# A change to a kernel

A Trainium2 kernel in raw Bass. Each change is traced through the code before it is run; then its result is given, and at the end why.

## The inputs

From the reference program:

~~~python
D_MODEL = 1024
BATCH = 1
SEQ = 512
DEPTH = 1
HEAD_DIM = 64
A_HEADS = 8
DIL_PATTERNS = ((128, 1), (512, 4), (2048, 16))
DIL_BLOCK = 128
B_HEADS = 8
B_KV_HEADS = 2
B_GROUP = B_HEADS // B_KV_HEADS
CMP_LEN = 32
CMP_STRIDE = 16
CMP_HIDDEN = 128
SEL_BLOCK = 64
SEL_TOPN = 16
SEL_Q_CHUNK = 64
CMP_OVERLAP = (1.0, 2.0, 2.0, 2.0, 1.0)
WIN_LEN = 512
WIN_BLOCK = 128
N_BRANCH = 3
REL_BUCKETS = 32
REL_MAX_DIST = 2048
N_HEADS_TOTAL = A_HEADS + B_HEADS
FFN_HIDDEN = ((-(-8 * D_MODEL // 3)) + 255) // 256 * 256
RMS_EPS = 1e-6
A_WIDTH = A_HEADS * HEAD_DIM
B_WIDTH = B_HEADS * HEAD_DIM
KV_WIDTH = B_KV_HEADS * HEAD_DIM
GATE_WIDTH = B_HEADS * N_BRANCH
IN_SPLITS = (A_WIDTH, A_WIDTH, A_WIDTH, B_WIDTH, KV_WIDTH, KV_WIDTH, KV_WIDTH, KV_WIDTH, KV_WIDTH, KV_WIDTH, GATE_WIDTH)
IN_WIDTH = sum(IN_SPLITS)
SCALE = HEAD_DIM ** -0.5
DEPTH_2 = 2
GRID_W = 64
CTX_LEN = 256
AXIS_DIM = HEAD_DIM // 2
ROPE_THETA = 10000.0
EPS = 1e-6
Q_BLOCK = 128
N_MOD = 6
GLA_HEADS = 4
def setup_inputs(seed=0):
    out = dict(first_inputs(seed))
    for name, value in second_inputs(seed + 1).items():
        if name != "x":
            out[name + "_2"] = value
    return out
def setup_inputs(seed=0):
    import zlib
    import numpy as np
    out = dict(_drawn_inputs(seed))
    spreads = {}
    factors = {'norm1_g': 4.904,
     'rel_bias': 3.523,
     'cmp_k_b1': 8.0,
     'cmp_v_b1': 5.941,
     'norm2_g': 3.127,
     'norm_mix_2': 5.705,
     'norm_ffn_2': 3.452,
     'gla_gate_b_2': 4.685,
     'gla_out_norm_2': 8.0,
     'att_q_norm_2': 8.0,
     'att_k_norm_2': 8.0,
     'swa_sink_2': 8.0,
     'swa_q_norm_2': 8.0,
     'swa_k_norm_2': 8.0,
     'router_group_b_2': 7.654,
     'router_expert_b_2': 7.583}
    for name, (base, spread) in spreads.items():
        noise = np.random.default_rng([zlib.crc32(name.encode()), seed]).standard_normal(out[name].shape)
        drawn = base * np.exp(spread * noise) if base else spread * noise
        out[name] = jnp.asarray(drawn.astype(out[name].dtype))
    for name, factor in factors.items():
        out[name] = (out[name] * factor).astype(out[name].dtype)
    return out
~~~

## The kernel

This version passes the check below. Parts that the changes do not touch are left out, as marked.

~~~python
from contextlib import ExitStack
import itertools
import numpy as np
import concourse.bass as bass
from concourse import mybir
F32 = mybir.dt.float32
U8, U32, I32 = mybir.dt.uint8, mybir.dt.uint32, mybir.dt.int32
ALU = mybir.AluOpType
ACT = mybir.ActivationFunctionType
AXX = mybir.AxisListType.X
P = 128
D = 1024
# ... lines 13 to 45 left out
def shape_constants():
# ... lines 47 to 54 left out
    count = (d <= 128).astype(int) + (d % 4 == 0) + (d % 16 == 0)
    hot[BUCKETS, 0] = np.where((d >= 0) & (count > 0), np.log(np.maximum(count, 1)), NEG)
# ... lines 57 to 100 left out
class Banks:
    def __init__(self, k, owners, first=0, count=8, lane=0):
        self.k, self.owners, self.first, self.count = k, owners, first, count
# ... lines 104 to 106 left out
    def bank(self, u):
        return self.k.ps[:, self.first + u % self.count, :]
    def may_fill(self, pe, u):
        if u >= self.count:
            self.taken(pe, u - self.count)
    def taken(self, eng, v):
        o = self.owners[v]
        eng.wait_ge(self.taken_sems[o].sem, self.base[o] + self.owners[:v + 1].count(o))
# ... lines 115 to 149 left out
def alternate(n):
    return ["act" if i % 2 else "dve" for i in range(n)]
class Ring:
    def __init__(self, k):
        self.k, self.loads, self.next = k, [], 0
        self.landed_at, self.count = [], [0] * SLOTS
        self.early, self.behind = set(), {}
    def plan(self, parts):
        r = len(self.loads) % SLOTS
        self.count[r] += 16 * len(parts)
        self.landed_at.append(self.count[r])
        self.loads.append(parts)
        return len(self.loads) - 1
    def slot(self, n):
        return self.k.ring[:, n % SLOTS, :]
    def await_landed(self, pe, n):
        pe.wait_ge(self.k.landed[n % SLOTS], self.landed_at[n])
    def released(self, ins):
        ins.then_inc(self.k.weights_used, 1)
    def fill(self, sp):
        sp.wait_ge(self.k.x_landed_in[ST - 2], 16)
        for n, parts in enumerate(self.loads):
            if parts is None:
                continue
            if isinstance(parts, ExpertLoads):
                parts.fill(sp)
                continue
            if n in self.early:
                continue
            if n >= SLOTS:
                sp.wait_ge(self.k.weights_used, n - SLOTS + 1)
            if n in self.behind:
                self.behind[n].await_first_rows(sp)
            self.load(sp, n)
    def load(self, sp, n):
        for place, src in self.loads[n]:
            sp.dma_start(place(self.slot(n)), src).then_inc(self.k.landed[n % SLOTS], 16)
    def lend(self, loads):
        self.loads += [loads] + [None] * (SLOTS - 1)
        self.landed_at += [0] * SLOTS
        return len(self.loads) - SLOTS
def plan_columns(k, w, k0, kn, c0, cn):
    src = w[k0 * P:(k0 + kn) * P, c0:c0 + cn].rearrange("(c p) n -> p c n", p=P)
    return k.rg.plan([(lambda s: s[:, 0:kn * cn].rearrange("p (c n) -> p c n", c=kn), src)])
class Linear(Stage):
    def __init__(self, k, lhs, nk, w, width, tiles, take, owners=None, rows=P, norm=None):
        super().__init__(k)
        self.lhs, self.tiles, self.take_fn, self.nk, self.rows = lhs, tiles, take, nk, rows
        self.blocks = []
        for c0 in range(0, width, 512):
            cn = min(512, width - c0)
            slots = [(k0, min(4, nk - k0), plan_columns(k, w, k0, min(4, nk - k0), c0, cn)) for k0 in range(0, nk, 4)]
            self.blocks.append((c0, cn, slots))
        n = len(self.blocks) * len(tiles)
        self.banks = Banks(k, owners or alternate(n))
        done = lambda eng, i: self.banks.taken(eng, n - len(tiles) + i)
        self.norm = norm(done) if callable(norm) else norm and TileNorm(k, norm, done, 0 if n == 8 else 4)
        self.stores = callable(norm)
    def gpsimd(self, pool, ch):
        if self.stores:
            self.norm.gpsimd(pool)
    def tensor(self, pe):
        k, u0 = self.k, 0
        for c0, cn, slots in self.blocks[:-1] if self.norm else self.blocks:
            for si, (k0, kn, n) in enumerate(slots):
                k.rg.await_landed(pe, n)
                w = k.rg.slot(n)[:, 0:kn * cn].rearrange("p (c n) -> p c n", c=kn)
                for i, t in enumerate(self.tiles):
                    if si == 0:
                        self.banks.may_fill(pe, u0 + i)
                    for c in range(kn):
                        last = pe.matmul(self.banks.bank(u0 + i)[0:self.rows, 0:cn], self.lhs(k0 + c, t), w[:, c, :],
                                         start=(k0 + c == 0), stop=(k0 + c == self.nk - 1))
                    if si == len(slots) - 1 and i < len(self.tiles) - 1:
                        self.banks.filled(last)
                if si == len(slots) - 1:
                    self.banks.filled(last)
                    pe.drain().then_inc(k.weights_used, 1)
                else:
                    k.rg.released(last)
# ... lines 230 to 235 stand in the diff
        c0, cn, slots = self.blocks[-1]
        for i, t in enumerate(self.tiles):
            self.banks.may_fill(pe, u0 + i)
            for k0, kn, n in slots:
                k.rg.await_landed(pe, n)
                w = k.rg.slot(n)[:, 0:kn * cn].rearrange("p (c n) -> p c n", c=kn)
                for c in range(kn):
                    last = pe.matmul(self.banks.bank(u0 + i)[:, 0:cn], self.lhs(k0 + c, t), w[:, c, :],
                                     start=(k0 + c == 0), stop=(k0 + c == self.nk - 1))
                if i == len(self.tiles) - 1 and n != slots[-1][2]:
                    k.rg.released(last)
            self.banks.filled(last)
            if i == len(self.tiles) - 2 and len(self.norm.pairs) == 3:
                self.norm.turn(pe, 0)
        pe.drain().then_inc(k.weights_used, 1)
    def _take(self, eng, name, ch):
        u = 0
        for c0, cn, _ in self.blocks:
            for i, t in enumerate(self.tiles):
                if self.banks.owners[u] == name:
                    self.banks.await_full(eng, u)
                    self.banks.take(u, self.take_fn(eng, name, ch, t, c0, cn, self.banks.bank(u)[:, 0:cn]))
                    if self.norm and c0 == self.blocks[-1][0] and i:
                        self.norm.tile(eng, ch, i - 1)
                        if i == len(self.tiles) - 1 and len(self.norm.pairs) == 3:
                            self.norm.take(eng, name, 0)
                u += 1
    def vector(self, dve, ch):
        self._take(dve, "dve", ch)
        if self.norm:
            self.norm.tile(dve, ch, len(self.tiles) - 1)
            self.norm.vector(dve, ch)
    def scalar(self, act, ch):
        self._take(act, "act", ch)
        if self.norm:
            self.norm.scalar(act, ch)
def copy(eng, name, out, src, scale=None):
    if name == "act":
        return eng.activation(out, src, ACT.Copy, scale=1.0 if scale is None else scale)
    if scale is None:
        return eng.tensor_copy(out, src)
    return eng.tensor_scalar(out, src, scale, None, ALU.mult)
class Norm(Stage):
    def __init__(self, k, sets, banks=8):
        super().__init__(k)
        self.sets = sets
        self.tiles = [t for ts, _, _ in sets for t in ts]
        self.units = [(i, c) for i in range(len(sets)) for c in range(DK)]
        self.banks = Banks(k, alternate(len(self.units)), 0, banks)
        self.sq = k.norm_squares.reserve(len(self.tiles))
        self.rt = k.norm_roots.reserve(1)
        self.hn = k.norm_rows.reserve(len(self.tiles))
    def scalar(self, act, ch):
        k = self.k
        for i, t in enumerate(self.tiles):
            act.activation(k.HN[:, t, :], k.X[:, t, :], ACT.Square,
                           accum_out=k.ss[:, t:t + 1]).then_inc(k.norm_squares.sem, 1)
        act.wait_ge(k.norm_mean.sem, self.mean + 1)
        t0, t1 = self.tiles[0], self.tiles[-1] + 1
        act.activation(k.ss2[:, t0:t1], k.ss2[:, t0:t1], ACT.Sqrt).then_inc(k.norm_roots.sem, 1)
        self._take(act, "act")
    def vector(self, dve, ch):
        k = self.k
        t0, t1 = self.tiles[0], self.tiles[-1] + 1
        dve.wait_ge(k.norm_squares.sem, self.sq + len(self.tiles))
        dve.tensor_scalar(k.ss2[:, t0:t1], k.ss[:, t0:t1], 1.0 / D, EPS, ALU.mult, ALU.add).then_inc(k.norm_mean.sem, 1)
        dve.wait_ge(k.norm_roots.sem, self.rt + 1)
        ch.step(dve.reciprocal(k.rstd[:, t0:t1], k.ss2[:, t0:t1]))
        ch.wait()
        for i, t in enumerate(self.tiles):
            dve.tensor_scalar(k.HN[:, t, :], k.X[:, t, :], k.rstd[:, t:t + 1], None, ALU.mult).then_inc(k.norm_rows.sem, 1)
        self._take(dve, "dve")
    def tensor(self, pe):
        k = self.k
        for u, (i, c) in enumerate(self.units):
            ts = self.sets[i][0]
            if c == 0:
                pe.wait_ge(k.norm_rows.sem, self.hn + self.tiles.index(ts[-1]) + 1)
            self.banks.may_fill(pe, u)
            for j, t in enumerate(ts):
# ... lines 316 to 333 left out
def norm_stage(k, sets, banks=8):
# ... lines 335 to 337 left out
class TileNorm(Stage):
    def __init__(self, k, sets, ready, first, hn=None):
        super().__init__(k)
        self.sets, self.ready = sets, ready
        self.tiles = [t for ts, _, _ in sets for t in ts]
        self.hn = k.HN if hn is None else hn
        self.pairs = [t for ts, _, _ in sets for t in ts[::2]]
        self.units = [(i, t, c) for i, x in enumerate(sets) for t in x[0][::2] for c in range(0, DK, 2)]
        self.banks = Banks(k, alternate(len(self.units)), first, 4, lane=2)
        n = len(self.tiles)
        self.squares, self.roots, self.rows = k.norm_squares.reserve(n), k.norm_roots.reserve(n), k.norm_rows.reserve(n)
    def scalar(self, act, ch):
        for i in range(len(self.tiles)):
            if i == len(self.tiles) - 1 and len(self.pairs) == 3:
                self.take(act, "act", 0)
            self.square(act, i)
        for p in range(len(self.pairs) == 3, len(self.pairs)):
# ... lines 355 to 367 left out
    def vector(self, dve, ch):
        for p in range(len(self.pairs) == 3, len(self.pairs)):
            self.take(dve, "dve", p)
    def tensor(self, pe):
        for p in range(len(self.pairs) == 3, len(self.pairs)):
# ... lines 373 to 401 left out
class SoloNorm(TileNorm):
    def __init__(self, k, sets, ready, first):
        Stage.__init__(self, k)
        self.ready, self.hn = ready, k.HN
        self.tiles = [t for ts, _, _ in sets for t in ts]
        self.scales = [(gain, shift) for ts, gain, shift in sets for _ in ts]
        n = len(self.tiles)
        self.banks = Banks(k, alternate(2 * n), first, 4, lane=2)
# ... lines 410 to 434 left out
    def taken(self, pe, i):
        self.banks.taken(pe, 2 * i)
        self.banks.taken(pe, 2 * i + 1)
class RowAndTileNorm:
    def __init__(self, k, sets, gain, hn, done, ctx_landed, away, late):
# ... lines 440 to 447 left out
        self.norm = TileNorm(k, sets, ready, 0, hn)
        self.pairs = self.norm.pairs
# ... lines 450 to 499 left out
        self.banks = Banks(k, alternate(len(units)))
    def tensor(self, pe):
        for u, (src, rows, tiles, dst, scale) in enumerate(self.units):
# ... lines 503 to 507 left out
        for u, (src, rows, tiles, dst, scale) in enumerate(self.units):
# ... lines 509 to 515 left out
class PairAttention(Stage):
    def __init__(self, k, packs, width, probs, off_t, sbufs, tbanks, recips, loads=None, side=None):
# ... lines 518 to 558 left out
        self.add = k.packs_added.reserve(sum(not pk["first"] for pk in packs))
        self.extra, x = {}, 0
        for pi, pk in enumerate(packs):
            if not pk["first"]:
# ... lines 563 to 590 left out
        return u.get("tiles") or [(ui, 0, u["n"])]
# ... lines 592 to 604 left out
    def tensor(self, pe):
        k, N = self.k, len(self.units)
        for i in range(N + 3):
# ... lines 608 to 654 left out
                for a in range(self.packs[pi]["tiles"]):
                    last = pe.transpose(self.t.bank(r)[:, a * P:(a + 1) * P], self.recips[:, a * P:(a + 1) * P], k.ident[:, :])
                self.t.filled(last)
            if 0 <= j < N:
                pi, ui, u = self.units[j]
                for c, h, b0, bn in self.chunks[j]:
                    self.t.taken(pe, c)
# ... lines 662 to 695 left out
                    m = 2 * self.packs[pi]["tiles"]
# ... lines 697 to 706 left out
                act.activation(self.raw(pi), self.split(pi, self.O(self.packs[pi]["tiles"] * P)),
                               ACT.Copy).then_inc(k.out_taken.sem, 1)
# ... lines 709 to 723 left out
    def vector(self, dve, ch):
# ... lines 725 to 728 left out
        for i in range(N + 4):
# ... lines 730 to 762 left out
                    m = self.packs[pi]["tiles"]
# ... lines 764 to 774 left out
            if pi is not None:
# ... lines 776 to 780 left out
                self.t.take(r, dve.tensor_tensor(raw, self.split(pi, self.t.bank(r)[:, 0:pk["tiles"] * P]), raw, ALU.mult))
                self.t.taken(dve, r)
# ... lines 783 to 787 left out
                m = 2 * pk["tiles"]
# ... lines 789 to 803 left out
                shape = (P, pk["tiles"], 2, 64)
# ... lines 805 to 833 left out
def keep_awake(pe, k, bank, n):
    for _ in range(n):
        pe.matmul(k.ps[:, bank, 0:P], k.ident[:, :], k.ident[:, :], start=True, stop=True)
class Load(Stage):
    def __init__(self, k, pairs):
        super().__init__(k)
        self.pairs = pairs
        self.base = k.small_landed.reserve(16 * len(pairs))
    def gpsimd(self, pool, ch):
        for dst, src in self.pairs:
            pool.dma_start(dst, src).then_inc(self.k.small_landed.sem, 16)
        pool.wait_ge(self.k.small_landed.sem, self.base + 16 * len(self.pairs))
# ... lines 846 to 862 left out
class ModSums:
    ROUNDS = [(l, r) for l in range(2) for r in range(3)]
    HOOKS = 20
    def __init__(self, k, A, dram, bank, slots, acc, biases):
        self.k, self.A, self.dram, self.bank, self.slots, self.acc, self.biases = k, A, dram, bank, slots, acc, biases
# ... lines 868 to 872 left out
        self.turned, self.taken = k.mods_turned.reserve(n), k.mods_taken.reserve(n)
# ... lines 874 to 898 left out
    def tensor(self, pe, h):
        k = self.k
        for i, last in enumerate(self.last):
            acc = self.acc[i % 2]
            if h == last + 1:
                pe.wait_ge(k.mods_used.sem, self.used + DK * (i + 1))
                if i:
                    pe.wait_ge(k.mods_taken.sem, self.taken + i)
# ... lines 907 to 916 left out
    def vector(self, dve, ch, h):
# ... lines 918 to 935 left out
        for i, last in enumerate(self.last):
# ... lines 937 to 945 left out
            if h == last + 2:
# ... lines 947 to 950 left out
                if r == 2:
                    dve.wait_ge(k.mods_taken.sem, self.taken + i + 1)
# ... lines 953 to 967 left out
class Start(Stage):
    def __init__(self, k, x, sets, pairs):
        super().__init__(k)
        self.x, self.pairs = x, pairs
        self.small = k.small_landed.reserve(16 * len(pairs))
# ... lines 973 to 977 left out
        self.norm = TileNorm(k, sets, ready, 0)
    def small_landed(self, eng):
        eng.wait_ge(self.k.small_landed.sem, self.small + 16 * len(self.pairs))
    def gpsimd(self, pool, ch):
        for dst, src in self.pairs:
# ... lines 983 to 1006 left out
        self.banks = Banks(k, ["dve"] * 4, 6, 2, lane=1)
# ... lines 1008 to 1027 left out
class Compress(Stage):
# ... lines 1029 to 1075 left out
    def taken(self, dve):
        k = self.k
        dve.wait_ge(k.psum_full.sem, self.kc_full + 1)
        dve.tensor_copy(k.kcmp[:, :], k.ps[:, 4, 0:NCMP])
        dve.wait_ge(k.psum_full.sem, self.kc_full + 2)
        dve.tensor_copy(k.vcmp[0:NCMP, :], k.ps[0:NCMP, 5, 0:2 * HD])
# ... lines 1082 to 1088 left out
class InProjection(Stage):
    READY, INSIDE, END = 2, (3, 4), 5
    def __init__(self, k, w, blocks, load, compress):
# ... lines 1092 to 1101 left out
        self.banks = Banks(k, owners, 0, 4, lane=1)
        self.gated = k.step_done.reserve(1)
        self.early = None
    def gpsimd(self, pool, ch):
        self.early.prefetch(pool)
# ... lines 1107 to 1150 left out
    def vector(self, dve, ch):
        k = self.k
        for u, x in enumerate(self.units):
            self._take(dve, "dve", u)
            if u == self.last_of(self.READY):
                dve.wait_ge(k.small_landed.sem, self.load.base + 16 * len(self.load.pairs))
                self.banks.taken(dve, 0)
                self.banks.taken(dve, 1)
# ... lines 1159 to 1165 left out
            if x[0] == self.END and u == self.last_of(self.END) - 2:
                self.compress.taken(dve)
# ... lines 1168 to 1189 left out
        for tiles, c0, heads, groups in self.parts[i:i + 1]:
# ... lines 1191 to 1231 left out
class EvenIn(Stage):
    ORDER = ([4, 5, 0, 1, 2, 3], [5, 4, 3, 2, 1, 0])
    AFTER = {-1: 2, 0: 1, 1: 1, 2: 1, 3: 2, 4: 1, 5: 2}
    def __init__(self, k, w, heads, pairs):
        super().__init__(k)
        self.heads, self.pairs = heads, pairs
# ... lines 1238 to 1252 left out
        keys += [("pair", i) for i in range(len(pairs))]
# ... lines 1254 to 1312 left out
    def gate_products(self, pe):
        k = self.k
        self.lin.taken(pe, 1)
# ... lines 1316 to 1337 left out
    def scores(self, pe, lv):
        k = self.k
        if lv < 0:
            self.lin.taken(pe, 9)
# ... lines 1342 to 1370 left out
    def state(self, pe, i):
        k = self.k
        self.gla.taken(pe, self.at["turn", 5])
        for d in range(2):
            t, u = self.ORDER[d][i], self.at["state", i, d]
            self.gla.may_fill(pe, u)
            self.lin.taken(pe, self.columns_of(2, t))
# ... lines 1378 to 1382 left out
    def output(self, pe, t):
        k = self.k
        self.lin.taken(pe, self.columns_of(2, t))
        self.gla.taken(pe, self.at["score", 6, NT - 1])
        pe.wait_ge(k.gla_qk.sem, self.qpart + 8)
        before = [self.ORDER[d].index(t) for d in range(2)]
        inter = [d for d in range(2) if before[d]]
        for d in inter:
            self.gla.taken(pe, self.at["state", before[d] - 1, d])
# ... lines 1392 to 1406 left out
    def turn_heads(self, pe):
        k = self.k
        pe.wait_ge(k.gla_heads.sem, self.normed + 1)
        for i, (src, dst, ts, scale) in enumerate(self.pairs):
# ... lines 1411 to 1415 left out
    def head_copies(self, act, which):
        for i in which:
            src, dst, ts, scale = self.pairs[i]
# ... lines 1419 to 1494 left out
    def vector(self, dve, ch):
# ... lines 1496 to 1508 left out
        for b in range(2):
            self.lin.taken(dve, self.columns_of(b, NT - 1))
# ... lines 1511 to 1545 left out
    def queries(self, dve, lv):
        k = self.k
        if lv == 0:
            self.lin.taken(dve, 9)
# ... lines 1550 to 1552 left out
    def score_copies(self, dve, lv):
        k = self.k
        for v in range(NT):
# ... lines 1556 to 1562 left out
            else:
                if v == 0:
                    self.gla.taken(dve, u - 1)
# ... lines 1566 to 1581 left out
    def state_sums(self, dve, ch, i):
        k = self.k
        for d in range(2):
# ... lines 1585 to 1589 left out
            self.gla.taken(dve, self.at["state", i - 1, d])
# ... lines 1591 to 1594 left out
    def squares(self, dve, ch, ts):
        k = self.k
        for t in ts:
            self.gla.taken(dve, self.at["out", t, 1])
# ... lines 1599 to 1603 left out
    def results(self, dve, ch):
# ... lines 1605 to 1611 left out
        for t in range(NT):
            self.lin.taken(dve, self.columns_of(3, t))
# ... lines 1614 to 1620 left out
    def gpsimd(self, pool, ch):
        k = self.k
        self.lin.taken(pool, 9)
# ... lines 1624 to 1629 left out
class Loading(Stage):
    def __init__(self, k, pairs):
        super().__init__(k)
        self.pairs = pairs
        self.base = k.gate_rows.reserve(16 * len(pairs))
    def gpsimd(self, pool, ch):
        for dst, src in self.pairs:
            pool.dma_start(dst, src).then_inc(self.k.gate_rows.sem, 16)
    def vector(self, dve, ch):
        dve.wait_ge(self.k.gate_rows.sem, self.base + 16 * len(self.pairs))
class Router(Stage):
    def __init__(self, k, l, tiles, rows):
        super().__init__(k)
        self.l, self.tiles, self.rows_out = l, tiles, rows
        self.lots = [(a, min(a + ST, len(tiles))) for a in range(0, len(tiles), ST)]
        self.banks = Banks(k, ["act", "dve"][:len(self.lots)] + ["dve"])
# ... lines 1646 to 1658 left out
    def tensor(self, pe):
# ... lines 1660 to 1668 left out
        for u, (a, b) in enumerate(self.lots):
            self.banks.taken(pe, u)
# ... lines 1671 to 1681 left out
    def scalar(self, act, ch):
        k, n = self.k, len(self.tiles)
        def rows_of(i):
# ... lines 1685 to 1688 left out
            self.rows.taken(act, 2 * i + 1)
# ... lines 1690 to 1703 left out
    def vector(self, dve, ch):
# ... lines 1705 to 1720 left out
        self.banks.taken(dve, u)
# ... lines 1722 to 1760 left out
class Dispatch(Stage):
# ... lines 1762 to 1764 left out
        self.banks = Banks(k, ["dve"] * 3)
        self.hot = k.step_done.reserve(2)
        self.ready = k.lists_ready.reserve(1)
    def tensor(self, pe):
# ... lines 1769 to 1771 left out
        both = mo.either[:, 0:n, :].rearrange("p n e -> p (n e)")
        self.banks.filled(pe.matmul(self.banks.bank(0)[:, 0:16 * n], mo.before, both, start=True, stop=True))
        self.banks.filled(pe.matmul(self.banks.bank(1)[:, 0:16 * n], mo.ones, both, start=True, stop=True))
        keep_awake(pe, k, 3, 36)
# ... lines 1776 to 1780 left out
    def vector(self, dve, ch):
# ... lines 1782 to 1792 left out
        either, rank, before, tmp = (x[:, 0:n, :] for x in (mo.either, mo.rank, mo.prior, mo.tmp))
# ... lines 1794 to 1805 left out
        self.banks.take(1, dve.tensor_tensor(mo.count, total[:, n - 1, :], before[:, n - 1, :], ALU.add))
        self.banks.taken(dve, 1)
        do(dve.tensor_scalar(mo.count, mo.count, 1.0 / HALF, None, ALU.mult))
        count_of(mo.halves, mo.count, NEXP, 2 * n - 1, ALU.is_gt)
# ... lines 1810 to 1814 left out
        do(dve.tensor_tensor_scan(mo.first, mo.ones[:, 0:NEXP], mo.late, 0.0, ALU.mult, ALU.max))
        do(dve.tensor_tensor(mo.end, mo.end, mo.first, ALU.add))
        do(dve.tensor_tensor(mo.first, mo.end, mo.halves, ALU.subtract))
        do(dve.scalar_tensor_tensor(rank, over_tokens(mo.first), float(HALF), rank, ALU.mult, ALU.add))
# ... lines 1819 to 1825 left out
        pairs = mo.pair_hot[:, 0:2 * n, 0:m]
        ch.step(dve.tensor_tensor(pairs, mo.iota[:, 0:m].unsqueeze(1).to_broadcast((P, 2 * n, m)),
# ... lines 1828 to 1831 left out
        for i in range(2):
            half = pairs[:, n * i:n * i + n, :]
# ... lines 1834 to 1844 left out
        count_of(mo.count, mo.last, NEXP, m - 1, ALU.is_ge)
        dve.tensor_copy(k.last_pair[:, :], mo.count)
# ... lines 1847 to 1850 left out
class ExpertLoads:
    def __init__(self, k, l, A, router, dispatch, gu_full, y_full):
# ... lines 1853 to 1859 left out
        self.early = []
    def fill(self, sp):
# ... lines 1862 to 1882 left out
        if self.early:
# ... lines 1884 to 1886 left out
        for n in self.early:
# ... lines 1888 to 1900 left out
class Experts(Stage):
    def __init__(self, k, l, A, router, dispatch, rows, y):
        super().__init__(k)
        self.m, self.rows, self.y, self.router = dispatch.m, rows, y, router
        self.gated = len(router.tiles) == ST
        m = self.m
        def per_tile(name):
            return k.moe_sems[name].sem, k.moe_sems[name].reserve(m)
        def copies(tallies):
            return [(tallies[n].sem, tallies[n].reserve(m)) for n in ("scalar", "vector")]
        self.gu_act, self.gu_dve = copies(k.gu_copied)
        self.down_act, self.down_dve = copies(k.down_copied)
        self.x_transposed, self.x_out_act, self.x_out_dve = per_tile("x_transposed"), per_tile("x_out_act"), per_tile("x_out_dve")
        self.gu_full, self.silu_ready, self.hid_ready = per_tile("gu_full"), per_tile("silu_ready"), per_tile("hid_ready")
        self.hid_transposed, self.hid_out = per_tile("hid_transposed"), per_tile("hid_out")
        self.y_full, self.y_out_act, self.y_out_dve = per_tile("y_full"), per_tile("y_out_act"), per_tile("y_out_dve")
        self.w = ExpertLoads(k, l, A, router, dispatch, self.gu_full, self.y_full)
        self.x_landed = [(k.x_landed[p].sem, k.x_landed[p].reserve(16 * ((m + 1 - p) // 2))) for p in range(2)]
        self.y_stored = [(k.y_stored[p].sem, k.y_stored[p].reserve(16 * ((m + 1 - p) // 2))) for p in range(2)]
    @staticmethod
    def after(eng, s, tiles):
        eng.wait_ge(s[0], s[1] + tiles)
    def run(self, eng, prologue, step, epilogue):
        prologue()
        for t in range(self.m):
            step(t // 2, t % 2, t == self.m - 1)
        epilogue(self.m // 2, self.m % 2)
    def tensor(self, pe):
        k, w, m = self.k, self.w, self.m
        ps, mo = k.ps, k.mo
        low, high = slice(0, HALF), slice(HALF, P)
        def x_transposes(t):
            p = t % 2
            pe.wait_ge(self.x_landed[p][0], self.x_landed[p][1] + 16 * (t // 2) + 16)
            for c in range(DK):
                last = pe.transpose(ps[:, 2 + c // 4, (c % 4) * P:(c % 4 + 1) * P], mo.xg[:, p, c * P:(c + 1) * P], k.ident[:, :])
            last.then_inc(self.x_transposed[0], 1)
        def down(t, e):
            p = t % 2
            self.after(pe, self.down_act, t + 1)
            self.after(pe, self.down_dve, t + 1)
            self.after(pe, self.hid_out, t + 1)
            if t:
                if not self.gated:
                    self.after(pe, self.y_out_act, t)
                self.after(pe, self.y_out_dve, t)
            for hf in range(2):
                for c in range(2):
                    at = 1024 * c + 512 * hf
                    pe.matmul(ps[low, 5 + hf, :], mo.hidT[:, p, c, low], w.columns(e, 2, at), start=(c == 0), stop=(c == 1))
                    last = pe.matmul(ps[high, 5 + hf, :], mo.hidT[:, p, c, high], mo.wd[:, p, at:at + 512],
                                     start=(c == 0), stop=(c == 1))
            last.then_inc(self.y_full[0], 1)
        keep_awake(pe, k, 7, 17 if m > 16 else 30)
        x_transposes(0)
        e = w.expert_of(pe, 0)
        before = None
        for t in range(m):
            p = t % 2
            self.after(pe, self.gu_act, t + 1)
            self.after(pe, self.gu_dve, t + 1)
            self.after(pe, self.x_out_act, t + 1)
            self.after(pe, self.x_out_dve, t + 1)
            if t >= 2:
                self.after(pe, self.hid_ready, t - 1)
            for c in range(DK):
                j, at = c // 4, 512 * (c % 4)
                pe.matmul(ps[low, p, :], mo.xT[:, p, c, low], w.columns(e, j, at), start=(c == 0), stop=(c == DK - 1))
                last = pe.matmul(ps[high, p, :], mo.xT[:, p, c, high], mo.wgu[:, p, j, at:at + 512],
                                 start=(c == 0), stop=(c == DK - 1))
            last.then_inc(self.gu_full[0], 1)
            after = w.expert_of(pe, 2 * t + 2) if t + 1 < m else None
            if t:
                down(t - 1, before)
            else:
                x_transposes(1)
            before, e = e, after
            self.after(pe, self.hid_ready, t + 1)
            for c in range(2):
                last = pe.transpose(ps[:, 4 + 3 * p, c * P:(c + 1) * P], mo.hid[:, p, c * P:(c + 1) * P], k.ident[:, :])
            last.then_inc(self.hid_transposed[0], 1)
            if t + 2 < m:
# ... lines 1983 to 1988 stand in the diff
        if not (isinstance(b, int) and b == 0):
            eng.wait_ge(self.y_stored[p][0], self.y_stored[p][1] + 16 * b)
    def scalar(self, act, ch):
        k, mo, ps = self.k, self.k.mo, self.k.ps
        def x_out(b, p):
            self.after(act, self.x_transposed, 2 * b + p + 1)
            act.activation(mo.xT[:, p, 0:4, :].rearrange("p c n -> p (c n)"), ps[:, 2, :], ACT.Copy).then_inc(self.x_out_act[0], 1)
        def y_out(b, p):
            if self.gated:
                return
            self.after(act, self.y_full, 2 * b + p + 1)
            self.y_buffer_free(act, b, p)
            act.activation(mo.ysb[:, p, 0:512], ps[:, 5, :], ACT.Copy).then_inc(self.y_out_act[0], 1)
        def y_store(b, p):
            t = 2 * b + p
            if not self.gated:
                self.after(act, self.y_out_act, t + 1)
            self.after(act, self.y_out_dve, t + 1)
            to = self.y[bass.ds(t, 1)].rearrange("o p n -> p (o n)")
            act.dma_start(to, mo.ysb[:, p, :]).then_inc(self.y_stored[p][0], 16)
        w, second = self.w, [None] * self.m
        def gate_up_copy(t):
            second[t] = w.expert_of(act, 2 * t + 1)
            if t >= 2:
                self.after(act, self.gu_full, t - 1)
            w.await_gate_up(act, second[t])
            act.activation(mo.wgu[:, t % 2, 1, :], w.columns(second[t], 1, 0, SLOT), ACT.Copy).then_inc(self.gu_act[0], 1)
        def down_copy(t):
            if t >= 2:
                self.after(act, self.y_full, t - 1)
            w.await_down(act, second[t])
            act.activation(mo.wd[:, t % 2, 1024:SLOT], w.columns(second[t], 2, 1024, 1024), ACT.Copy).then_inc(self.down_act[0], 1)
        def step(b, p, final):
            t = 2 * b + p
            peeled = isinstance(t, int)
            if not final:
                gate_up_copy(t + 1)
            self.after(act, self.gu_full, t + 1)
            if not (peeled and t < 2):
                self.after(act, self.hid_ready, t - 1)
            act.activation(mo.silu[:, p, :], ps[:, p, 0:EXH], ACT.Silu).then_inc(self.silu_ready[0], 1)
            first = peeled and t == 0
            if first:
                x_out(0, 1)
            else:
                y_out(b - (p == 0), 1 - p)
            self.after(act, self.hid_transposed, t + 1)
            act.activation(mo.hidT[:, p].rearrange("p c n -> p (c n)"), ps[:, 4 + 3 * p, 0:EXH], ACT.Copy).then_inc(self.hid_out[0], 1)
            if t + 2 < self.m:
                x_out(b + 1, p)
            if not first:
                y_store(b - (p == 0), 1 - p)
            down_copy(t)
        def first():
            self.router.await_rows(act)
            gate_up_copy(0)
            x_out(0, 0)
        def epilogue(b, p):
            y_out(b - (p == 0), 1 - p)
            y_store(b - (p == 0), 1 - p)
            for q in range(2):
                act.wait_ge(self.y_stored[q][0], self.y_stored[q][1] + 16 * ((self.m + 1 - q) // 2))
        self.run(act, first, step, epilogue)
    def vector(self, dve, ch):
        k, mo, ps = self.k, self.k.mo, self.k.ps
        def x_out(b, p):
            self.after(dve, self.x_transposed, 2 * b + p + 1)
            dve.tensor_copy(mo.xT[:, p, 4:8, :].rearrange("p c n -> p (c n)"), ps[:, 3, :]).then_inc(self.x_out_dve[0], 1)
        def y_out(b, p):
            self.after(dve, self.y_full, 2 * b + p + 1)
            self.y_buffer_free(dve, b, p)
            if self.gated:
                both = ps[:, 5:7, :].rearrange("p b n -> p (b n)")
                dve.tensor_tensor(mo.ysb[:, p, :], both, k.gatebc[:, 0, :], ALU.mult).then_inc(self.y_out_dve[0], 1)
            else:
                dve.tensor_copy(mo.ysb[:, p, 512:1024], ps[:, 6, :]).then_inc(self.y_out_dve[0], 1)
        w, second = self.w, [None] * self.m
        def gate_up_copy(t):
            second[t] = w.expert_of(dve, 2 * t + 1)
            if t >= 2:
# ... lines 2069 to 2076 left out
        def first():
# ... lines 2078 to 2097 left out
        self.run(dve, first, step, lambda b, p: y_out(b - (p == 0), 1 - p))
# ... lines 2099 to 2112 left out
        self.tiles, self.y, self.out = tiles, y, out
# ... lines 2114 to 2138 left out
class CombineProject(Stage):
    BUFFERS = 4
    def __init__(self, k, y, w, gains, norm, first_load, late_loads, rope, qT, kT, scale, early):
# ... lines 2142 to 2144 left out
        self.norm = SoloNorm(k, norm, lambda eng, i: eng.wait_ge(k.both_done.sem, self.done + i + 1), 0)
# ... lines 2146 to 2151 left out
        for _ in range(SLOTS):
# ... lines 2153 to 2155 left out
            if r >= 3:
                early.append(loads[c0, k0])
            if c0 == OK_:
                k.rg.behind[loads[c0, k0]] = self
        k.rg.early.update(early)
        self.query_slots = [[loads[OQ + 512 * b, k0] for k0 in (0, 4)] for b in range(2)]
        self.key_slots = [loads[OK_, k0] for k0 in (0, 4)]
        self.banks = Banks(k, ["act"] * (2 * ST + NT), 4, 4)
# ... lines 2164 to 2189 left out
    def tensor(self, pe):
        k = self.k
        keep_awake(pe, k, 7, 62)
# ... lines 2193 to 2213 left out
    def unit(self, pe, u, t, slots, cn):
        k = self.k
        self.norm.taken(pe, t)
# ... lines 2217 to 2224 left out
    def turn_queries(self, pe, b):
        k, z = self.k, self.k.Zb(OD_W)
        pe.wait_ge(k.heads_normed.sem, self.normed + b + 1)
        for i in (NT - 2, NT - 1):
            self.norm.taken(pe, i)
# ... lines 2230 to 2243 left out
        norm = self.norm
# ... lines 2245 to 2287 left out
    def head_roots(self, act, u):
        k = self.k
        t, c0, _, heads, at = self.place(u)
        self.banks.taken(act, u)
# ... lines 2292 to 2300 left out
        k, norm = self.k, self.norm
# ... lines 2302 to 2376 left out
class GatedTurned(Stage):
# ... lines 2378 to 2408 left out
    def scalar(self, act, ch):
        k = self.k
        for i in range(self.chunks):
            self.gu.await_full(act, 2 * i)
            if i >= 2:
                self.gu.taken(act, 2 * i - 3)
# ... lines 2415 to 2417 left out
    def vector(self, dve, ch):
        k = self.k
        for i in range(self.chunks):
            self.gu.await_full(dve, 2 * i + 1)
            self.gu.taken(dve, 2 * i)
# ... lines 2423 to 2425 left out
def two_blocks(nc, A, C, out, scratch):
    ctx = ExitStack()
    with ctx:
# ... lines 2429 to 2442 left out
        k.ps = ctx.enter_context(nc.psum_tensor("ps", [P, 8, 512], F32))
# ... lines 2444 to 2529 left out
        mo.count, mo.halves, mo.end, mo.first, mo.last, mo.pace, mo.late = (zb(NEXP) for _ in range(7))
# ... lines 2531 to 2533 left out
        mo.iota, mo.before, mo.ones, mo.token = zb(P), zb(P), zb(P), zb(NT)
        bound = pairs_bound(NT * P)
        mo.xg = k.Z[:, at[0]:at[0] + 2 * D].rearrange("p (a n) -> p a n", a=2)
        mo.both = [k.Z[:, at[0] + 2 * D * i:at[0] + 2 * D * (i + 1)].rearrange("p (s n) -> p s n", s=2) for i in range(NT)]
# ... lines 2538 to 2583 left out
        k.mods_full, k.mods_added, k.mods_turned, k.mods_taken, k.mods_stored = (
            tally("mods_" + n) for n in ("full", "added", "turned", "taken", "stored"))
# ... lines 2586 to 2591 left out
        add = stages.append
# ... lines 2593 to 2596 left out
        first = [(k.ident[:, :], C["ident"]), (k.gains[:, :, :], A["gains"]), (table, A["table"]), (hot, C["hot"]), (k.cc[:, :, :], A["cc"])]
        pairs = [(k.cmpmask[:, :, :], C["cmpmask"]), (k.cmpvalid[:, :], C["cmpvalid"]),
# ... lines 2599 to 2602 left out
        for i, n in enumerate(("att_q_norm_2", "att_k_norm_2", "swa_q_norm_2", "swa_k_norm_2")):
            pairs.append((k.hgain[:, i, :], bc(A[n], HD)))
        for l in range(2):
            pairs += [(k.rw[:, l, :, 0:4], A["router_group_w_2"][l].rearrange("(c p) n -> p c n", p=P)),
# ... lines 2607 to 2625 left out
        add(Together(k, Start(k, A["x"][0], [(seq, gain(0), None)], first), BiasRows(k, table, hot, bias_rows)))
# ... lines 2627 to 2637 left out
        start, spread, small = ModStart(k), BiasSpread(k, bias_rows, scratch["bias"], scratch["spread"]), Load(k, pairs)
# ... lines 2639 to 2655 left out
        for b in range(4):
            us = causal(b, 4 + b, AV + 2 * b * HD, len(loads))
            us[0]["load"], us[-1]["frees"] = len(loads), True
            packs.append(dict(units=us, tiles=ST, first=True, out=k.HT[:, b, 0:SEQ], gate=None, sink=None, load=len(loads)))
            loads.append([bias_of(2 * b), bias_of(2 * b + 1)])
        for rr in range(4):
# ... lines 2662 to 2665 left out
            packs.append(dict(base, units=[cmp], first=True, gate=gates[0]))
            slc, win = causal(8 + rr, 12, VSL, len(loads)), causal(8 + rr, 13, VW, len(loads))
            slc[0]["load"], win[-1]["frees"] = len(loads), True
            packs.append(dict(base, units=slc, first=False, gate=gates[1]))
            packs.append(dict(base, units=win, first=False, gate=gates[2]))
            loads.append([bias_of(A_HEADS + rr), bias_of(A_HEADS + 4 + rr)])
        projection.early = PairAttention(k, packs, 640, z[:, :, 0:640].rearrange("p (b h) n -> p b h n", b=2), 7168, 1, 4,
                                         k.modrow, loads)
        add(projection.early)
# ... lines 2675 to 2717 left out
        def moe(l, tiles, to=None):
# ... lines 2719 to 2732 left out
        pairs = []
        for ts in (seq, ctxt):
            pairs += [(head_pair(ze, EQ, r), eqT[:, r, cols_of(ts)], ts, scale) for r in range(4)]
            pairs.append((cols(ze, EK), ekT[:, cols_of(ts)], ts, None))
        add(EvenIn(k, A["ev_w_in_2"][0], heads, pairs))
        add(Transposes(k, mixT_units(EV_W, [P * b for b in range(4)], allt)))
        packs = []
        for rr in range(4):
            for ts, lo, kt in ((seq, 0, allt), (ctxt, SEQ, ctxt)):
# ... lines 2742 to 2749 left out
                packs.append(dict(units=us, tiles=len(ts), first=True, out=k.HT[:, 4 + rr, cols_of(ts)], gate=None, sink=None))
# ... lines 2751 to 2761 left out
        add(CombineProject(k, scratch["y"][0], A["od_w_in_2"][0], (k.hgain[:, 2, :], k.hgain[:, 3, :]), mod_sets(1, 0, True),
                           (band, C["band"]), [(oddrope, C["rope"])] + gate_loads(1, 2, 1, oddgate), oddrope, oqT, okT, scale,
                           experts.w.early))
        packs = []
        for rr in range(8):
# ... lines 2767 to 2776 left out
            packs.append(dict(units=us, tiles=ST, first=True, out=k.HT[:, rr, 0:SEQ], gate=None,
# ... lines 2778 to 2832 left out
    both = np.stack([gate, up], 5).transpose(0, 1, 2, 4, 3, 5, 6).reshape(2, NEXP, 2, P, SLOT)
# ... lines 2834 to 2873 left out
~~~

## The check

Each version is built for the chip and then run in the instruction-level simulator with its race detector on. The run must end, and the outputs must be finite and agree with the reference within bounds. A version can fail by a data race, a semaphore race, a deadlock, NaN or inf, wrong values, a read of memory that it has not written, or a refusal by the build. The simulator fills memory that was never written with NaN and refuses most reads of bytes that still belong to an earlier tile.

## Change 1, to the kernel above

~~~diff
--- before.py
+++ after.py
@@ -230,6 +230,8 @@
             u0 += len(self.tiles)
         if self.norm:
             self.last_block(pe, u0)
+            if len(self.norm.pairs) == 3:
+                keep_awake(pe, k, self.banks.first + u0 % self.banks.count, 32)
             self.norm.tensor(pe)
     def last_block(self, pe, u0):
         k = self.k
@@ -1983,6 +1985,7 @@
                 self.after(pe, self.x_out_act, t + 2)
                 self.after(pe, self.x_out_dve, t + 2)
                 x_transposes(t + 2)
+        keep_awake(pe, k, 2, 16)
         down(m - 1, before)
         pe.drain().then_inc(k.weights_used, SLOTS)
     def y_buffer_free(self, eng, b, p):
~~~

### Trace

1. Hunk 1, in `Linear.tensor`: when `len(self.norm.pairs) == 3`, 32 matmuls `k.ident` x `k.ident` are added between `last_block` and `self.norm.tensor(pe)`. They write columns 0:128 of bank `first + u0 % count`. No wait or increment is added. Hunk 2, in `Experts.tensor`: 16 such matmuls go into bank 2, columns 0:128, after the loop over `t` and before the last `down`. Again no semaphore.

2. Operands. `keep_awake` multiplies `k.ident` as float32 into `k.ps[:, bank, 0:P]`, 128 columns within one 2 KiB bank, with `start=True, stop=True`. The same form is used elsewhere with literal banks. The operands are legal, and `ident` is loaded in `Start`. What remains is whether each bank is free.

3. Hunk 2, bank 2. Who uses it? `x_transposes` writes banks 2 and 3, ACT reads bank 2 in `x_out`, and DVE reads bank 3. The last transposes are for tile m-1, issued at t = m-3. At t = m-1 the PE executes `self.after(pe, self.x_out_act, t + 1)`, a count of m, so all m ACT reads of bank 2 have finished. `if t + 2 < m` is false for the last two trips, so nothing refills the bank. The other banks here are 0 and 1 (gate/up), 4 and 7 (hidden), 5 and 6 (down). Bank 2 is idle, and the new matmuls meet no reader.

4. Hunk 2, neighbours. `down(m - 1, before)` writes banks 5 and 6 after its own waits, and the drain with `then_inc(k.weights_used, SLOTS)` still follows. The counts are unchanged. A later stage's PE writes to bank 2 follow in the PE's program order; the Trainium skill states that MATMULs start and complete in that order.

5. Hunk 1, which bank? For a width of 1024 there are two blocks of 512, so `u0 = len(tiles)` after the first block, and `Banks(k, owners or alternate(n))` has first 0, count 8. With four tiles n = 8, u0 = 4, and the new bank is 4. With six tiles n = 12, u0 = 6, and the new bank is 6.

6. Four tiles and three pairs: possible through a callable norm such as `RowAndTileNorm`, whose `TileNorm(k, sets, ready, 0, hn)` works in banks 0 to 3. Bank 4 then holds only Linear's unit 4. Whether `turn(pe, 0)` covers the read of that unit depends on lines left out.

7. Six tiles (512 + 256 rows, three pairs): `TileNorm(k, norm, done, 0 if n == 8 else 4)` gives first 4, and its `Banks(..., first, 4, lane=2)` covers banks 4 to 7. Each pair has units c = 0, 2, 4, 6: four units, in banks 4, 5, 6, 7. So pair 0, unit 2 lies in bank 6, the same bank as `0 + 6 % 8`.

8. Is pair 0 in that bank when the new matmuls run? In `last_block`, units 6..11 use banks 6, 7, 0, 1, 2, 3. At i = 4, `self.norm.turn(pe, 0)` is called, so the transposes of pair 0 fill banks 4 to 7 before i = 5 is computed. The body of `turn` is left out, but the range of banks and the unit list are printed.

9. Has pair 0 been read by then? The vector side's `TileNorm.vector` starts at p = 1 for three pairs; pair 0 is taken through `self.norm.take(eng, name, 0)` in `Linear._take`, under `i == len(self.tiles) - 1`. That point follows `await_full` of unit 11, its take and `norm.tile(eng, ch, i - 1)`. ACT's share comes just before its last square. The PE, after unit 11, only executes `pe.drain().then_inc(k.weights_used, 1)` and then the new matmuls. The drain waits for the PE itself, not for a reader. Bank 6 is thus overwritten with identity while its unit is still to be copied.

10. Does any wait close it? `may_fill` for units 6..11 waits on Linear units at most 3, and the next norm `may_fill` is inside `norm.tensor`, after the new lines. No printed wait stands between the matmuls and the norm's read. Does this shape occur? The guard for three pairs with the choice `else 4` is written for n = 12, and `mod_sets(1, 0, True)` and `allt` show six-tile work; the constructing call is left out.

11. Weighing: hunk 2 is closed by the `x_out_act` wait. Hunk 1 sets unordered PE writes against the copy out of bank 6, a race that the detector should meet before the spoilt normalised columns show as wrong values. A data race is the forecast.

Verdict before the run: it fails with a data race (chance of passing: 9 in 100).

### Result

The version failed with a data race.

~~~text
PsumBankConflict: PSUM bank conflict (core 0): DVE READ(ps) and the earlier PE WRITE(ps) both use PSUM bank 6, partitions 0-31, and nothing orders them: the earlier instruction is PE instruction #3307 and engine DVE is only synchronized with PE instructions through #3290.
Prior Instruction I-5156 :  PE Matmult out=[dt.float32@ps_set+3072:[[4096, 128], [1, 128]]] in=[dt.float32@ident_set:[[128, 128], [1, 128]], dt.float32@ident_set:[[128, 128], [1, 128]]] start_tensor_calc=True stop_tensor_calc=True tile_size=(128, 128) tile_position=(0, 0) 
Current Instruction I-13690 : DVE TensorScalarPtr wait:S[psum_full_2]>=31 out=[dt.float32@wide_set+15360:[[18432, 128], [1, 256]]] in=[dt.float32@ps_set+3072:[[4096, 128], [1, 256]], dt.float32@mg_set+20:[[64, 128], [1, 1]], dt.float32@mc_set+56:[[192, 128], [1, 1]]] op0=AluOpType.mult reverse0=False op1=AluOpType.add reverse1=False apply_transpose=False is_tensor_scalar_addr=False is_scalar_tensor_tensor=False is_tensor_tensor_scan=False negate_second_output=False 
~~~

## Trying a fix

Steps 7 to 10 found this: the PE matmul at `ps_set+3072` is the warm-up in bank 6, and DVE, synchronized only through #3290, reads pair 0 there after #3307. The repair needs a bank outside the norm's range, with its Linear reader awaited: that of unit `u0 + 2`.

~~~diff
--- before.py
+++ after.py
@@ -232,5 +232,6 @@
             self.last_block(pe, u0)
             if len(self.norm.pairs) == 3:
-                keep_awake(pe, k, self.banks.first + u0 % self.banks.count, 32)
+                self.banks.taken(pe, u0 + 2)
+                keep_awake(pe, k, self.banks.first + (u0 + 2) % self.banks.count, 32)
             self.norm.tensor(pe)
     def last_block(self, pe, u0):
~~~

With six tiles, unit 8 is in bank 0, outside norm banks 4 to 7; with four, unit 6 is in bank 6, outside 0 to 3. The added wait orders its reader first. The take precedes `norm.tile` for that unit and needs no later PE work, so no deadlock appears. Later takes of one owner are ordered after those counted. The left-out `RowAndTileNorm` body and other stages' use of the banks remain the risk. Chance of passing: 88 in 100.

The patched version passed the check.

The run confirms that the 32 matmuls pass in a bank whose Linear unit has been taken, and with hunk 2 still in place; the patched version was not run on a chip. The patch cures the fault and keeps both hunks. With four tiles, it gives up the freedom of these matmuls to start before unit `u0 + 2` is copied. Hunk 2 was never run alone, and whether the four-tile form is built is not printed.

## Why change 1 failed

The Trainium skill's PSUM page has the rule: guard PSUM by bank and quadrant with a semaphore, since the chip does not arbitrate. A PE drain gives no such guard against a reader. Before the change PE put nothing between `last_block` and `self.norm.tensor(pe)`, whose body is left out in part.

A chip could be harmed too: where they run before the copy, the matmuls replace columns 0:128 of unread values, and the same page reports that a PE write concurrent with a VectorE read in one bank and quadrant raises `PSUM_COLLISION`.

The trace in hindsight. The forecast was right, and for the reported cause. Steps 7 to 9 decided it, and they hold. Step 9's point at which DVE takes pair 0 depends on owners that are not printed, and steps 8 and 10 rest on the left-out bodies of `turn` and `norm.tensor`. The result bears out step 10's reading that the six-tile shape occurs. Step 3's finding that bank 2 is idle agrees with the patched version, which keeps that call unchanged.

To carry over. When filler matmuls are added between two PE phases, work out the bank number for each tile count and list what lies there unread, from the phase before or placed early for the next one; then look for a wait on the reader, since a PE drain gives none.
